# A change to a kernel

A Trainium2 kernel in raw Bass. Each change is traced through the code before it is run; then its result is given, and at the end why.

## The inputs

From the reference program:

~~~python
D_MODEL = 1024
BATCH = 1
SEQ = 512
DEPTH = 1
N_META = 16
HEAD_DIM = 64
SWA_Q_HEADS = D_MODEL // (2 * HEAD_DIM)
SWA_KV_HEADS = max(SWA_Q_HEADS // 4, 1)
SWA_GROUP = SWA_Q_HEADS // SWA_KV_HEADS
FOX_HEADS = D_MODEL // (2 * HEAD_DIM)
SWA_Q_W = SWA_Q_HEADS * HEAD_DIM
SWA_KV_W = SWA_KV_HEADS * HEAD_DIM
FOX_W = FOX_HEADS * HEAD_DIM
D_MIX = SWA_Q_W + FOX_W
OFF_QA = SWA_Q_W
OFF_KA = OFF_QA + SWA_KV_W
OFF_VA = OFF_KA + SWA_KV_W
OFF_QB = OFF_VA + FOX_W
OFF_KB = OFF_QB + FOX_W
OFF_VB = OFF_KB + FOX_W
D_PROJ = OFF_VB + FOX_HEADS
WINDOW = 128
BLOCK = 128
N_BUCKETS = 32
MAX_DISTANCE = 128
D_FF = -(-8 * D_MODEL // (3 * 256)) * 256
EPS = 1e-6
NEG_INF = -1e30
DEPTH_2 = 2
CONF_WIDTH = 512
CONF_KERNEL = 31
SC_WIDTH = 512
SC_KERNEL = 3
MLA_HEADS = 8
QK_NOPE = 64
QK_ROPE = 32
V_HEAD = 64
Q_LORA = 384
KV_LORA = 256
MLA_WIDTH = MLA_HEADS * V_HEAD
ROPE_THETA = 10000.0
Q_BLOCK = 128
N_BRANCH = 3
LN_EPS = 1e-5
RMS_EPS = 1e-6
ADA_SCALE = 0.5
def setup_inputs(seed=0):
    out = dict(first_inputs(seed))
    for name, value in second_inputs(seed + 1).items():
        if name != "x":
            out[name + "_2"] = value
    return out
def setup_inputs(seed=0):
    import zlib
    import numpy as np
    out = dict(_drawn_inputs(seed))
    spreads = {}
    factors = {'sinks': 8.0,
     'b_ada_2': 4.742,
     'conv_a_w_2': 3.335,
     'conv_a_b_2': 8.0,
     'ln_a_g_2': 8.0,
     'ln_a_b_2': 8.0,
     'w_a_out_2': 3.112,
     'q_norm_g_2': 8.0,
     'kv_norm_g_2': 8.0,
     'w_uq_2': 8.0,
     'w_ukv_2': 5.327,
     'w_c_out_2': 5.282}
    for name, (base, spread) in spreads.items():
        noise = np.random.default_rng([zlib.crc32(name.encode()), seed]).standard_normal(out[name].shape)
        drawn = base * np.exp(spread * noise) if base else spread * noise
        out[name] = __import__('jax').numpy.asarray(drawn.astype(out[name].dtype))
    for name, factor in factors.items():
        out[name] = (out[name] * factor).astype(out[name].dtype)
    return out
~~~

## The kernel

This version passes the check below. Parts that the changes do not touch are left out, as marked.

~~~python
import math
from contextlib import ExitStack
import numpy as np
import concourse.bass as bass
from concourse import mybir
ALU = mybir.AluOpType
ACT = mybir.ActivationFunctionType
AX = mybir.AxisListType
F32 = mybir.dt.float32
F32R = mybir.dt.float32r
I32 = mybir.dt.int32
P = 128
T = 512
NM = 16
D = 1024
KD = D // P
DH = 64
HEADS = 8
FF = 2816
KF = FF // P
NB = T // P
# ... lines 22 to 26 left out
MLA_SCALE = (64 + 32) ** -0.5
# ... lines 28 to 33 left out
S_IN, S_OUT, S_GU, S_DOWN = 0, 9, 13, 35
# ... lines 35 to 43 left out
V_LAG, V_LAB = V_CAB + KC, V_CAB + 2 * KC
# ... lines 45 to 51 left out
class Tally:
    def __init__(self, base=0):
        self.base, self.n = base, 0
    def add(self, k=1):
        self.n += k
    def val(self, extra=0):
        return self.base + (self.n + extra)
class Fills:
    def __init__(self, base0=0, base1=0):
        self.f = [Tally(base0), Tally(base1)]
    def take(self, b):
        self.f[b].add()
        return self.f[b].val()
class Chain:
    def __init__(self, eng, sem, base=0):
        self.eng, self.sem, self.base, self.n = eng, sem, base, 0
# ... lines 68 to 71 left out
    def need(self, mark):
        self.eng.wait_ge(self.sem, self.base + mark)
    def link(self, ins):
        self.need(self.mark(ins))
# ... lines 76 to 79 left out
SQ1, SQ2 = 4 * KD, 5 + 2 * KC + EARLY + KD
SPREADS1 = 4
# ... lines 82 to 100 stand in the diff
        t = i // KD
# ... lines 102 to 111 stand in the diff
        base = (nc.sbuf_base + 31) // 32 * 32
        at = [base]
        def sb_at(name, shape, dt, offset):
            assert offset + 4 * int(np.prod(shape[1:])) <= nc.sbuf_usable_end // 32 * 32, name
            return nc.alloc_sbuf_tensor_at(name, shape, dt, offset=offset)
        def sb(name, shape, dt=F32, offset=None):
            if offset is not None:
                at[0] = offset
            t = sb_at(name, shape, dt, at[0])
            at[0] += (4 * int(np.prod(shape[1:])) + 31) // 32 * 32
            return t
        def sem(name):
            return ctx.enter_context(nc.semaphore(name))
# ... lines 125 to 137 left out
        ident = sb("ident", [P, P])
        ones = sb("ones", [P, P])
        mask = sb("mask", [P, NM + 384 + P])
# ... lines 141 to 144 left out
        eps = sb("eps", [P, 2])
# ... lines 146 to 152 left out
        nmax = sb("nmax", [P, 4])
        rsum = sb("rsum", [P, 4])
        rinv = sb("rinv", [P, 4])
        esink = sb("esink", [P, 4])
# ... lines 157 to 159 left out
        warm = sb("warm", [P, 1])
        lnp = sb("lnp", [P, 4, KD])
        delta, var = rsum, rinv
        R0 = at[0]
        o_qb = at[0]
        Qb = sb("Qb", [P, HEADS, T])
# ... lines 166 to 174 stand in the diff
        oh = [t[:, :] for t in fox_h] + [Xh[:, 4 + i, :] for i in range(4)]
        ol = [t[:, :] for t in fox_l] + [Xl[:, 4 + i, :] for i in range(4)]
        o_b0 = at[0]
# ... lines 178 to 186 stand in the diff
        tabb_hi = sb("tabb_hi", [33, HEADS, P], F32R, offset=o_p)
        o_hot = at[0]
        onehot = sb("onehot", [33, ROW])
        onehot_r = sb_at("onehot_r", [33, ROW], F32R, o_hot)
# ... lines 191 to 201 left out
        sinkb = sb("sinkb", [P, 8])
        nsink = sb("nsink", [P, 8])
        tab = sb("tab", [33, 8])
        ntab = sb("ntab", [33, 8])
# ... lines 206 to 211 stand in the diff
        y = sb("y", [P, KD, T])
        act_h = sb("act_h", [P, 4, T], F32R)
# ... lines 214 to 255 left out
        ps = ctx.enter_context(nc.psum_tensor("ps", [P, 8 * T], F32))
        def bank(b, n=T, p0=0, p1=P, c0=0):
            return ps[p0:p1, b * T + c0:b * T + c0 + n]
        def vec(L, c):
            return vec2[:, bass.ds(L, 1), c]
        B_O, B_ST = 6, 7
# ... lines 262 to 272 left out
        tile_full = sem("tile_full")
        slot_done = sem("slot_done")
        bank_read = [sem("bank_read0"), sem("bank_read1")]
# ... lines 276 to 305 left out
        nsink_done = sem("nsink_done")
        va_copied = sem("va_copied")
# ... lines 308 to 313 stand in the diff
        brow_out = sem("brow_out")
        bias_in = sem("bias_in")
        s_full = sem("s_full")
        max_done = sem("max_done")
        exp_done = sem("exp_done")
        p_done = sem("p_done")
        t_full = sem("t_full")
        pt_done = sem("pt_done")
        pv_done = sem("pv_done")
        o_hi = sem("o_hi")
        o_lo = sem("o_lo")
# ... lines 325 to 358 left out
        def _(sp):
# ... lines 360 to 363 left out
            for g in range(N_SLOTS):
                if g >= NBUF:
                    sp.wait_ge(slot_done, g - NBUF + 1)
# ... lines 367 to 370 left out
            sp.wait_ge(out_done, 64)
        @block.gpsimd
# ... lines 373 to 378 stand in the diff
                pool.dma_start(view, a[src]).then_inc(consts_in, 16)
            pool.dma_start(bfb[:, :], a["b_forget"].partition_broadcast(P)).then_inc(consts_in, 16)
            pool.dma_start(sinkb[:, :], a["sinks"].partition_broadcast(P)).then_inc(consts_in, 16)
            pool.dma_start(pos[:, :], a["positions"].partition_broadcast(P)).then_inc(pos_in, 16)
            def add_up(n, norm, tiles):
# ... lines 384 to 387 left out
                pool.wait_ge(s0, c0)
                pool.wait_ge(s1, c1)
                nc.gpsimd.tensor_tensor(acc[:, :], first, second, ALU.add).then_inc(sq_added, 2)
# ... lines 391 to 394 left out
            def squares(k0, n, ready):
                return [(sq[:, (k0 + j) % 2, :], sq_ready, ready + (j + 1)) for j in range(n)]
            for i in range(2):
                heads = slice(HEADS // 2 * i, HEADS // 2 * (i + 1))
                pool.wait_ge(brow_done, heads.stop)
# ... lines 400 to 405 stand in the diff
            skew(bias0[:, :, 0:NM], ROW_W + P - 1 + P, NM)
            skew(bias0[:, :, NM:NM + P], P - 1 + P, P)
            skew(bias1[:, :, 0:NM], ROW_W + P - 1, NM)
            skew(bias1[:, :, NM:NM + 2 * P], P - 1, 2 * P)
            pool.wait_ge(cum_done, 2)
            pool.wait_ge(rows_out, 1)
            pool.dma_start(Kb[64:65, :, :], cum[:, :]).then_inc(aug_in, 16)
            pool.dma_start(Qb[65:66, :, :], ncum[:, NM:NM + T]).then_inc(aug_in, 16)
            pool.wait_ge(slot_done, S_OW + 1)
# ... lines 415 to 446 left out
        def _(pe):
            def wait_fill(fills, b):
                v = fills.f[b].val()
                if not (isinstance(v, int) and v == 0):
                    pe.wait_ge(bank_read[b], v)
                fills.take(b)
            def mm3(o_, whi, wlo, xhi, xlo, start, stop):
                nc.tensor.matmul(o_, whi, xhi, start=start, stop=False)
                nc.tensor.matmul(o_, whi, xlo, start=False, stop=False)
                return nc.tensor.matmul(o_, wlo, xhi, start=False, stop=stop)
# ... lines 457 to 459 left out
            def split_ready(g, part=3):
                pe.wait_ge(w_lo_done, 4 * g + part + 1)
            def w(g, c0, n=P):
                return w_hi[:, g % NBUF, c0:c0 + n], w_lo[:, g % NBUF, c0:c0 + n]
            def pair_tile(g, j, fills, xwait=None, xh=Xh[:, :, :], xl=Xl[:, :, :]):
                wait_fill(fills, j)
                for k in range(KD):
                    if xwait is not None:
                        pe.wait_ge(*xwait(k))
                    whi, wlo = w(g, k * 2 * P + j * P)
# ... lines 470 to 507 left out
            HALF = (NM + T) // 2
# ... lines 509 to 511 left out
            def keys_tile(g, j, first_row):
                wait_fill(fills, j)
                for k in range(KD):
                    if k == 4:
                        bias_row(first_row)
                    whi, wlo = w(g, k * 2 * P + j * P)
# ... lines 518 to 535 left out
            for k in range(KD):
                pe.wait_ge(lo_done, k + 1)
                split_ready(0, k // 2)
                for j in range(2):
                    whi, wlo = w(0, k * 2 * P + j * P)
# ... lines 541 to 569 left out
            pe.wait_ge(brow_done, HEADS)
            for b in range(2):
                pe.wait_ge(bank_read[b], fills.f[b].val())
            pe.wait_ge(v_read, 1)
            wait_fill(fills, 0)
            for g in (3, 4):
                split_ready(g)
                for t in range(NB):
                    for kk in range(4):
                        k = 4 * (g - 3) + kk
                        whi, wlo = w(g, kk * T, T)
# ... lines 581 to 583 left out
                    if g == 4:
                        last.then_inc(tile_full, 1)
                for kk in range(4):
                    k = 4 * (g - 3) + kk
                    whi, wlo = w(g, kk * T, T)
                    last = mm3(bank(0, T, 0, NM), Xh1[:, k, 0:NM], Xl1[:, k, 0:NM], whi, wlo, k == 0, k == KD - 1)
                last.then_inc(slot_done, 1)
                if g == 3:
# ... lines 592 to 595 left out
                    for t in range(NB):
                        last = nc.tensor.matmul(bank(B_ST, T - P * t, 0, 8, c0=P * t), ls[:, t, :],
                                                cum_tri[:, 0:T - P * t], start=False, stop=t == NB - 1)
                    last.then_inc(cum_full, 1)
            split_ready(5)
# ... lines 601 to 677 stand in the diff
            def dense(until):
                nonlocal done
                for i in range(done, until):
                    tile, k, n, g, j = dense_step(i)
                    if k == 0:
                        split_ready(g)
                        wait_fill(fills, tile % 2)
                    if g < S_OF:
                        whi, wlo = w(g, k * 2 * P + j * P)
                        xh, xl = Xh1[:, k, NM:NM + T], Xl1[:, k, NM:NM + T]
                    else:
                        if tile == Q2_TILES + QA_TILES:
                            pe.wait_ge(o_lo, k + 1)
                        whi, wlo = w(g, k * T + j * P)
                        xh, xl = oh[k], ol[k]
                    last = mm3(bank(tile % 2), whi, wlo, xh, xl, k == 0, k == n - 1)
# ... lines 694 to 708 stand in the diff
            for b in range(2):
                pe.wait_ge(bank_read[b], fills.f[b].val())
# ... lines 711 to 737 stand in the diff
                    pe.wait_ge(lo_done, ready + k + 1)
                    if norm is not None and k == KD - 1:
                        token_sums(norm, (norm + 1) * KD, (), B_ST)
                    for i in range(4):
# ... lines 742 to 745 left out
                        whi, wlo = w(g + i // 2, k * 2 * P + i % 2 * P)
                        last = mm3(bank(b0 + i), whi, wlo, Xh[:, k, :], Xl[:, k, :], k == 0, k == KD - 1)
                        if k == KD - 1:
                            last.then_inc(tile_full if i % 2 == 0 else slot_done, 1)
# ... lines 750 to 758 left out
            for g in range(S_GU + 2, S_DOWN):
                split_ready(g)
                for j in range(2):
                    pe.wait_ge(bank_read[j], fills.f[j].val(-1))
                    fills.take(j)
                    for k in range(KD):
                        whi, wlo = w(g, k * 2 * P + j * P)
                        last = mm3(bank(2 * ((g - S_GU) % 2) + j), whi, wlo, Xh[:, k, :], Xl[:, k, :],
                                   k == 0, k == KD - 1)
                    last.then_inc(tile_full if j == 0 else slot_done, 1)
# ... lines 769 to 775 left out
            def down_slot(q):
                g = S_DOWN + q
                split_ready(g)
                def product(kk, j):
                    r = 2 * (q % 2) + kk
                    whi, wlo = w(g, kk * D + j * P)
# ... lines 782 to 808 left out
            for L in range(LAYERS):
                fills = Fills(FILL1[0] + FILL2 * L, FILL1[1] + FILL2 * L)
                G = SLOTS1 + SLOTS2 * L
# ... lines 812 to 818 left out
                for j in range(2):
                    fills.f[j].add(2)
                    for k in range(KD):
                        whi, wlo = w(G + 2, k * 2 * P + j * P)
# ... lines 823 to 829 left out
                for s in range(2):
# ... lines 831 to 834 left out
                    for j in range(4):
                        wait_fill(fills, j % 2)
                        for k in range(3):
                            whi, wlo = w(g, k * 4 * P + j * P)
# ... lines 839 to 913 left out
                for s in range(4):
                    g = G + (L_WO + s)
                    split_ready(g)
                    for j in range(2):
                        wait_fill(fills, j)
                        for k in range(KD):
# ... lines 920 to 923 left out
                            whi, wlo = w(g, k * 2 * P + j * P)
# ... lines 925 to 951 left out
        def _(sc):
            def act_(o_, i_, f, **kw):
                return nc.scalar.activation(o_, i_, f, **kw)
            def slot_hi(g, part=None):
                if g >= N_SLOTS:
                    return
                sc.wait_ge(w_landed[g % NBUF], 16 * (g // NBUF + 1))
                if g >= NBUF:
                    sc.wait_ge(slot_done, g - NBUF + 1)
                c = slice(0, SLOT) if part is None else slice(part * SLOT // 4, (part + 1) * SLOT // 4)
                last = act_(w_hi[:, g % NBUF, c], w_raw[:, g % NBUF, c], ACT.Copy)
                last.then_inc(w_hi_done, 4 if part is None else 1)
# ... lines 964 to 973 left out
            def full(tf, g, last):
                if last:
                    sc.wait_ge(slot_done, g + 1)
                else:
                    tf.add()
                    sc.wait_ge(tile_full, tf.val())
# ... lines 980 to 985 left out
            def bias_row(hd):
                sc.wait_ge(brow_full, hd + 1)
                act_(brow[:, hd, 0:ROW_W], bank(4, ROW_W), ACT.Copy)
                act_(brow[:, hd, ROW_W:ROW], bank(5, ROW_M), ACT.Copy).then_inc(brow_done, 1)
            def token_root(norm, b):
                sc.wait_ge(sum_full, norm + 1)
                act_(rs[:, :], bank(b, NB), ACT.Sqrt, bias=eps[:, 0:1]).then_inc(rt_done, 1)
            sc.wait_ge(init_done, 1)
            act_(warm[:, :], eps[:, 0:1], ACT.Sqrt)
            for j in range(KD):
                sc.wait_ge(x_in[j // 2], 16)
                square(h[:, j, :], j, j)
                if j == 1:
                    sc.wait_ge(meta_in, 32)
                    act_(sqm[:, :, :], metaT[:, :, :], ACT.Square, scale=D ** -0.5).then_inc(meta_sq, 1)
                    act_(wf_hi[:, :, :], wf[:, :, :], ACT.Copy).then_inc(wf_ready, 1)
                if j == 5:
                    sc.wait_ge(meta_full, 1)
                    act_(Rm[:, :], bank(B_O, NM), ACT.Sqrt, bias=eps[:, 0:1]).then_inc(meta_rt, 1)
            slot_hi(0, 0)
            token_root(0, B_ST)
            for part in range(1, 4):
                slot_hi(0, part)
            for j in range(KD):
                hi(Xh1[:, j, :], j, j, Xf1[:, j, :])
# ... lines 1011 to 1018 stand in the diff
            slot_hi(2)
            sc.wait_ge(logits_full, 1)
            act_(cum[:, 0:HALF], bank(B_O, HALF, 0, 8), ACT.Copy)
            act_(cum[:, HALF:2 * HALF], bank(B_ST, HALF, 0, 8), ACT.Copy).then_inc(logits_read, 1)
# ... lines 1023 to 1040 left out
            act_(fa[:, :, :], fa[:, :, :], ACT.Exp, scale=-1.0).then_inc(act_own, 1)
            sc.wait_ge(act_own, 2)
            act_(fa[:, :, :], fa[:, :, :], ACT.Ln, bias=ones[:, 0:1]).then_inc(f_log, 1)
# ... lines 1044 to 1054 left out
            sc.wait_ge(slot_done, 5)
            act_(Vm[0:NM, P:P + T], bank(0, T, 0, NM), ACT.Copy).then_inc(bank_read[0], 1)
            def queries_read(hd0, b):
                for e in range(2):
                    last = act_(Qb[0:DH, hd0 + e, :], bank(b, T, DH * e, DH * (e + 1)), ACT.Copy, scale=-0.125)
                last.then_inc(bank_read[b], 1)
            slot_hi(6)
            sc.wait_ge(rows_out, 1)
# ... lines 1063 to 1094 stand in the diff
            def dense_read(t):
                last = t % 2 == 1 if t < Q2_TILES + QA_TILES else (t - Q2_TILES - QA_TILES) % 4 == 3
                g = S_Q2 + t // 2 if t < Q2_TILES + QA_TILES else S_OF + (t - Q2_TILES - QA_TILES) // 4
# ... lines 1098 to 1100 left out
                elif t < Q2_TILES + QA_TILES:
                    act_(Qa[:, t - Q2_TILES, :], bank(t % 2), ACT.Copy, scale=-0.125).then_inc(bank_read[t % 2], 1)
# ... lines 1103 to 1119 stand in the diff
                for j in range(4):
                    full(tf, s, j == 3)
                    n = 4 * (s - S_OW) + j
# ... lines 1123 to 1137 left out
            act_(R[:, :], bank(B_O), ACT.Copy).then_inc(r_copied, 1)
            sc.wait_ge(c_in, 16)
            act_(cact[:, :], cact[:, :], ACT.Silu).then_inc(cact_done, 1)
            def down_hi(q):
                if q >= 2:
                    sc.wait_ge(slot_done, q + (S_DOWN - 1))
                for kk in range(2):
                    act_(act_h[:, 2 * (q % 2) + kk, :], act[:, 2 * q + kk, :], ACT.Copy).then_inc(ah_done, 1)
# ... lines 1146 to 1174 left out
            for L in range(LAYERS):
                G = SLOTS1 + SLOTS2 * L
# ... lines 1177 to 1214 left out
                for j in range(4):
                    full(tf, G + L_UKV, False)
                    for e in range(2):
                        last = act_(K[0:DH, 2 * j + e, :], bank(j % 2, T, DH * e, DH * (e + 1)), ACT.Copy,
                                    scale=-MLA_SCALE)
# ... lines 1220 to 1323 left out
        def _(ve):
            own = Chain(ve, dve_own)
            def tt(o_, a_, b_, op):
                return nc.vector.tensor_tensor(o_, a_, b_, op)
            def ts(o_, a_, s1, s2, op0, op1=None):
                return nc.vector.tensor_scalar(o_, a_, s1, s2, op0, op1) if op1 is not None else \
                    nc.vector.tensor_scalar(o_, a_, s1, s2, op0)
            def stt(o_, a_, s_, b_, op0, op1):
                return nc.vector.scalar_tensor_tensor(o_, a_, s_, b_, op0, op1)
            def slot_lo(g, part=None):
                if g >= N_SLOTS:
                    return
                ve.wait_ge(w_hi_done, 4 * g + (4 if part is None else part + 1))
                c = slice(0, SLOT) if part is None else slice(part * SLOT // 4, (part + 1) * SLOT // 4)
                last = tt(w_lo[:, g % NBUF, c], w_raw[:, g % NBUF, c], w_hi[:, g % NBUF, c], ALU.subtract)
                last.then_inc(w_lo_done, 4 if part is None else 1)
# ... lines 1340 to 1410 left out
            for hd in range(HEADS):
                t = ts(tabb_hi[:, hd, :], ones[0:33, :], ntab[:, hd:hd + 1], None, ALU.mult)
            own.link(t)
            for hd in range(HEADS):
                last = stt(tabb_lo[:, hd, :], ones[0:33, :], ntab[:, hd:hd + 1], tabb_hi[:, hd, :],
# ... lines 1416 to 1421 stand in the diff
            ts(nsink[:, :], sinkb[:, :], -1.0, None, ALU.mult).then_inc(nsink_done, 1)
            slot_lo(2)
            nc.vector.memset(Kb[64:66, :, :], 1.0)
            slot_lo(3)
# ... lines 1426 to 1429 left out
            tt(fx[0:NM, NB, :], bank(B_O, 8, 0, NM, c0=32 + 8 * NB), bfb[0:NM, :], ALU.add).then_inc(f_biased, 1)
# ... lines 1431 to 1443 left out
            own.link(ts(ang, ang, ropec[:, 2:3], 3.1415925, ALU.add, ALU.min))
            ts(ang, ang, -3.1415925, None, ALU.max).then_inc(ang_done, 1)
            ve.wait_ge(cum_full, 1)
            nc.vector.tensor_copy(cum[:, 0:NM], bank(B_O, NM, 0, 8))
# ... lines 1448 to 1454 stand in the diff
                ve.wait_ge(tile_full, 1 + 3 + t)
                nc.vector.tensor_copy(V[:, t, P:P + T], bank(2 + t)).then_inc(v_read, 1)
            ve.wait_ge(rope_done, 1)
# ... lines 1458 to 1509 stand in the diff
            def raw_rest(j):
                ve.wait_ge(hi_done, KD + j + 1)
# ... lines 1512 to 1612 left out
            for L in range(LAYERS):
                own = Chain(ve, dve_own, OWN1 + OWN2 * L)
                tf = Tally(TF1 + TF2 * L)
                G = SLOTS1 + SLOTS2 * L
# ... lines 1617 to 1893 left out
    def pair(w, a, b):
        slots.append(_slot([_tile(w, a), _tile(w, b)]))
# ... lines 1896 to 1909 left out
    for r0 in (0, 512):
# ... lines 1911 to 1999 left out
~~~

## The check

Each version is built for the chip and then run in the instruction-level simulator with its race detector on. The run must end, and the outputs must be finite and agree with the reference within bounds. A version can fail by a data race, a semaphore race, a deadlock, NaN or inf, wrong values, a read of memory that it has not written, or a refusal by the build. The simulator fills memory that was never written with NaN and refuses most reads of bytes that still belong to an earlier tile. The race detector takes semaphore waits and drains, with what follows from them, as order. Queue order serves between TensorE's matmuls and transposes, except in the row-tile case below; on another engine it does not order a compute instruction's write after an earlier compute instruction's read, whatever the distance. It also counts as data races, when nothing orders them, two engines on one PSUM bank and 32-partition quadrant, reads included; two matmuls from different row tiles of one tiling mode into one bank and quadrant; and two Pool instructions in which different Q7 cores both read or both write the same 16 partitions, the cores being counted from each operand's start partition. A wait on an engine's compute instruction covers its earlier compute instructions. Most reads of SBUF or PSUM bytes last written under another tensor's name are refused, padding included.

## Change 1, to the kernel above

~~~diff
--- before.py
+++ after.py
@@ -82,19 +82,20 @@
 SQUARES2 = 5 + KC + KD
 NORM1, NORM2 = 4, 6
 SP1, SP2 = 2 * KD, KD + 5 + 3 * KC + KD
-OWN1, OWN2 = 166, 196
-UNITS = 2 * HEADS * NB
+OWN1, OWN2 = 134, 196
+BATCHES = 2 * HEADS * 2
+FOX_BATCHES = BATCHES // 2
 S_Q2, S_QA, S_OF, S_OW = 6, 7, 9, 11
 Q2_TILES, QA_TILES, OF_TILES = 2, 4, 8
 DENSE_STEPS = KD * (Q2_TILES + QA_TILES) + 4 * OF_TILES
-FIRST_STEPS = 4
-def dense_until(u):
+FIRST_STEPS = 7
+def dense_until(j):
     q2 = KD * Q2_TILES
-    if u < 0:
+    if j < 0:
         return FIRST_STEPS
-    if u < 12:
-        return FIRST_STEPS + (u + 1) * (q2 - FIRST_STEPS) // 12
-    return q2 + -(-(u - 11) * (DENSE_STEPS - q2) // (UNITS - 12))
+    if j < 6:
+        return FIRST_STEPS + (j + 1) * (q2 - FIRST_STEPS) // 6
+    return q2 + -(-(j - 5) * (DENSE_STEPS - q2) // (BATCHES - 6))
 def dense_step(i):
     n1 = KD * (Q2_TILES + QA_TILES)
     if i < n1:
@@ -102,10 +103,28 @@
         return t, i % KD, KD, S_Q2 + t // 2, t % 2
     t = (i - n1) // 4
     return Q2_TILES + QA_TILES + t, (i - n1) % 4, 4, S_OF + t // 4, t % 4
-def tiles_ended(u):
-    return [dense_step(i)[0] for i in range(dense_until(u - 1), dense_until(u))
+def tiles_ended(j):
+    return [dense_step(i)[0] for i in range(dense_until(j - 1), dense_until(j))
             if dense_step(i)[1] == dense_step(i)[2] - 1]
-SPLITS = {u0 + 2 * k: (g, k) for u0, g in ((1, 7), (9, 8), (18, 9), (31, 10), (44, 11), (55, 12)) for k in range(4)}
+SPLITS = {j0 + k: (g, k) for j0, g in ((0, 7), (4, 8), (9, 9), (15, 10), (22, 11), (27, 12)) for k in range(4)}
+def batch_blocks(j):
+    if j < FOX_BATCHES:
+        return (0, 3) if j % 2 == 0 else (1, 2)
+    return (0, 1) if j % 2 == 0 else (2, 3)
+def batch_keys(j, b):
+    return NM + P * (b + 1 if j < FOX_BATCHES else min(b, 1) + 1)
+def batch_columns(j):
+    first, second = batch_blocks(j)
+    n1, n2 = batch_keys(j, first), batch_keys(j, second)
+    c2 = T - NM if j < FOX_BATCHES and second == 3 else T
+    return ((first, n1, 0, 0), (second, n2, c2, n1))
+def batch_turned(j):
+    first, second = batch_blocks(j)
+    if j >= FOX_BATCHES:
+        return ((0, 0), (1, 0), (1, 1)) if second == 1 else ((2, 1), (2, 2), (3, 2), (3, 3))
+    if second == 3:
+        return ((0, 0), (3, 0), (3, 1), (3, 2), (3, 3))
+    return ((1, 0), (2, 0), (1, 1), (2, 1), (2, 2))
 def program(nc, a, out):
     ctx = ExitStack()
     with ctx:
@@ -166,9 +185,10 @@
         Qa = sb("Qa", [P, 4, T])
         o_kb = at[0]
         Kb = sb("Kb", [P, HEADS, NM + T])
-        Ka = sb("Ka", [P, NM + T])
+        o_ka = at[0]
+        at[0] += 4 * (NM + T)
         V = sb("V", [P, NB, 640])
-        Vm = sb("Vm", [NM, 640])
+        Vm = sb("Vm", [P, 640])
         y1 = sb_at("y1", [P, KD, T], F32, o_qb)
         fox_h = [sb_at(f"fox_h{i}", [P, T], F32R, o_kb + 8 * (NM + T) * i) for i in range(4)]
         fox_l = [sb_at(f"fox_l{i}", [P, T], F32R, o_kb + 8 * (NM + T) * i + 4 * T) for i in range(4)]
@@ -178,9 +198,9 @@
         bias0 = sb("bias0", [P, HEADS, NM + P])
         bias1 = sb("bias1", [P, HEADS, NM + 2 * P])
         o_p = at[0]
-        Pr = sb("Pr", [P, 3, NM + T])
-        PT = sb("PT", [P, NB, T])
-        PTm = sb("PTm", [NM, T])
+        Pr = sb("Pr", [P, 2, 2 * NM + 5 * P])
+        PT = sb("PT", [P, 2, 5 * P])
+        PTm = sb("PTm", [P, 2, 2 * P], offset=o_p + 15040)
         o_end = at[0]
         brow = sb_at("brow", [P, HEADS, ROW], F32, o_qb)
         assert 4 * HEADS * ROW <= 4 * (HEADS + 4) * T
@@ -206,6 +226,7 @@
         fx = sb("fx", [P, NB + 1, 8])
         fa = sb("fa", [P, NB + 1, 8])
         ls = sb("ls", [P, NB + 1, 8])
+        Ka = [sb_at("Ka0", [P, NM + T], F32, o_ka), sb("Ka1", [P, NM + T])]
         cum = sb("cum", [8, NM + T], offset=o_p + 10816)
         ncum = sb("ncum", [8, NM + T], offset=o_p + 10816 + 2112)
         act = sb("act", [P, KF, T], offset=R0)
@@ -308,6 +329,9 @@
         va_turned = sem("va_turned")
         v_read = sem("v_read")
         rows_out = sem("rows_out")
+        pads_zero = sem("pads_zero")
+        rows_zero = sem("rows_zero")
+        sink_done = sem("sink_done")
         tabb_done = sem("tabb_done")
         brow_full = sem("brow_full")
         brow_done = sem("brow_done")
@@ -373,6 +397,10 @@
         def _(pool):
             pool.dma_start(ident[:, :], a["ident"]).then_inc(first_in, 16)
             pool.dma_start(vec1[:, :], a["vec1"]).then_inc(first_in, 16)
+            for i, pad in enumerate((Vm[:, :], PTm[:, :, :], Ka[0][DH:P, :], Ka[1][0:DH, :], Kb[DH:P, :, :])):
+                if i:
+                    pool.wait_ge(pads_zero, i)
+                nc.gpsimd.memset(pad, 0.0).then_inc(pads_zero, 1)
             pool.wait_ge(x_in[3], 16)
             for dst, src in ((mask, "mask"), (vec2, "vec2"), (ropec, "ropec"), (cum_tri, "cum_tri")):
                 view = dst[:, :, :] if len(dst.shape) == 3 else dst[:, :]
@@ -400,6 +428,7 @@
                 pool.dma_start(scratch[heads, 0:P * ROW].rearrange("h (p r) -> p h r", r=ROW), brow[:, heads, :]
                                ).then_inc(brow_out, 16)
             pool.wait_ge(brow_out, 32)
+            nc.gpsimd.memset(Qb[DH:P, :, :], 0.0).then_inc(rows_zero, 1)
             def skew(dst, c0, n):
                 src = scratch[:, c0:c0 + P * (ROW - 1)].rearrange("h (p r) -> p h r", r=ROW - 1)[:, :, 0:n]
                 pool.dma_start(dst, src).then_inc(bias_in, 16)
@@ -601,77 +630,74 @@
             for j in range(2):
                 pair_tile(5, j, fills, None, Xh1[:, :, NM:NM + T], Xl1[:, :, NM:NM + T]
                           ).then_inc(tile_full if j == 0 else slot_done, 1)
-            def score_banks(u):
-                return 2 + 2 * (u % 2)
-            def fox_scores(u):
-                hd, b = u // NB, u % NB
-                c = score_banks(u)
-                q = Qb[0:66, hd, b * P:(b + 1) * P]
-                if b < 3:
-                    n = NM + P * (b + 1)
-                    return nc.tensor.matmul(bank(c + 1, n), q, Kb[0:66, hd, 0:n], start=True, stop=True)
-                nc.tensor.matmul(bank(c, NM, c0=T - NM), q, Kb[0:66, hd, 0:NM], start=True, stop=True)
-                return nc.tensor.matmul(bank(c + 1), q, Kb[0:66, hd, NM:NM + T], start=True, stop=True)
-            def swa_head(u):
-                i = (u - UNITS // 2) // NB
-                return i // 2, i % 2
-            def swa_scores(u):
-                i, kv = swa_head(u)
-                b = u % NB
-                c = score_banks(u)
-                r = slice(kv * DH, (kv + 1) * DH)
-                q = Qa[r, i, b * P:(b + 1) * P]
-                if b < 2:
-                    n = NM + P * (b + 1)
-                    return nc.tensor.matmul(bank(c + 1, n), q, Ka[r, 0:n], start=True, stop=True)
-                nc.tensor.matmul(bank(c + 1, NM), q, Ka[r, 0:NM], start=True, stop=True)
-                return nc.tensor.matmul(bank(c + 1, 2 * P, c0=NM), q, Ka[r, NM + P * (b - 1):NM + P * (b + 1)],
-                                        start=True, stop=True)
-            def scores(u):
-                if u >= 2:
-                    pe.wait_ge(pt_done, u - 1)
-                if u == UNITS // 4:
+            def buffer(j, c0, n, p1=P):
+                return ps[0:p1, 2 * T * (1 + j % 2) + c0:2 * T * (1 + j % 2) + c0 + n]
+            def fox_scores(j):
+                hd = j // 2
+                for b, n, c0, _ in batch_columns(j):
+                    q = Qb[:, hd, b * P:(b + 1) * P]
+                    if b == 3:
+                        nc.tensor.matmul(buffer(j, c0, NM), q, Kb[:, hd, 0:NM], start=True, stop=True)
+                        last = nc.tensor.matmul(buffer(j, T, T), q, Kb[:, hd, NM:NM + T], start=True, stop=True)
+                    else:
+                        last = nc.tensor.matmul(buffer(j, c0, n), q, Kb[:, hd, 0:n], start=True, stop=True)
+                return last
+            def swa_scores(j):
+                i, kv = (j - FOX_BATCHES) // 4, (j - FOX_BATCHES) // 2 % 2
+                for b, n, c0, _ in batch_columns(j):
+                    q = Qa[:, i, b * P:(b + 1) * P]
+                    if b < 2:
+                        last = nc.tensor.matmul(buffer(j, c0, n), q, Ka[kv][:, 0:n], start=True, stop=True)
+                    else:
+                        nc.tensor.matmul(buffer(j, c0, NM), q, Ka[kv][:, 0:NM], start=True, stop=True)
+                        last = nc.tensor.matmul(buffer(j, c0 + NM, 2 * P), q,
+                                                Ka[kv][:, NM + P * (b - 1):NM + P * (b + 1)], start=True, stop=True)
+                return last
+            def scores(j):
+                if j >= 2:
+                    pe.wait_ge(pt_done, j - 1)
+                if j == FOX_BATCHES // 2:
                     for b in range(2):
                         pe.wait_ge(bank_read[b], q2_fills[b])
-                if u >= UNITS // 2 and u % (2 * NB) == 0:
-                    i = (u - UNITS // 2) // (2 * NB)
+                if j >= FOX_BATCHES and j % 4 == 0:
+                    i = (j - FOX_BATCHES) // 4
                     pe.wait_ge(bank_read[i % 2], qa_fills[i])
-                (fox_scores if u < UNITS // 2 else swa_scores)(u).then_inc(s_full, 1)
-            def transposes(u):
-                b = u % NB
-                c = score_banks(u)
-                n = b + 1 if u < UNITS // 2 else min(b, 1) + 1
-                pe.wait_ge(p_done, u + 1)
-                nc.tensor.transpose(bank(c, P, 0, NM), Pr[:, u % 3, 0:NM], ident[:, :])
-                for k in range(n):
-                    last = nc.tensor.transpose(bank(c + 1, P, c0=P * k), Pr[:, u % 3, NM + P * k:NM + P * (k + 1)],
-                                               ident[:, :])
+                (fox_scores if j < FOX_BATCHES else swa_scores)(j).then_inc(s_full, 1)
+            def transposes(j):
+                pe.wait_ge(p_done, j + 1)
+                units = batch_columns(j)
+                for i, (_, _, _, r0) in enumerate(units):
+                    nc.tensor.transpose(buffer(j, P * i, P, NM), Pr[:, j % 2, r0:r0 + NM], ident[:, :])
+                r0_of = {b: r0 for b, _, _, r0 in units}
+                for m_, (b, k) in enumerate(batch_turned(j)):
+                    kk = k if j < FOX_BATCHES else k - max(b - 1, 0)
+                    c = r0_of[b] + NM + P * kk
+                    last = nc.tensor.transpose(buffer(j, 2 * P + P * m_, P), Pr[:, j % 2, c:c + P], ident[:, :])
                 last.then_inc(t_full, 1)
-            def out_block(hd, b):
+            def values(j):
+                hd = j // 2
+                if hd >= 4 and hd % 2 == 0 and j % 2 == 0:
+                    pe.wait_ge(o_lo, hd // 2 - 1)
+                pe.wait_ge(pt_done, j + 1)
                 e = hd % 2
-                return bank(B_O + hd // 2 % 2, P, DH * e, DH * (e + 1), c0=P * b)
-            def fox_pv(hd, b):
-                cols = slice(P + DH * hd, P + DH * (hd + 1))
-                o_ = out_block(hd, b)
-                q = slice(P * b, P * (b + 1))
-                nc.tensor.matmul(o_, Vm[0:NM, cols], PTm[0:NM, q], start=True, stop=False)
-                for k in range(b + 1):
-                    last = nc.tensor.matmul(o_, V[:, k, cols], PT[:, k, q], start=False, stop=k == b)
-                return last
-            def swa_pv(hd, b):
-                cols = slice(DH * (hd % 2), DH * (hd % 2 + 1))
-                o_ = out_block(hd, b)
-                q = slice(P * b, P * (b + 1))
-                nc.tensor.matmul(o_, Vm[0:NM, cols], PTm[0:NM, q], start=True, stop=False)
-                if b:
-                    nc.tensor.matmul(o_, V[:, b - 1, cols], PT[:, 0, q], start=False, stop=False)
-                return nc.tensor.matmul(o_, V[:, b, cols], PT[:, min(b, 1), q], start=False, stop=True)
-            def values(u):
-                hd, b = u // NB, u % NB
-                if hd >= 4 and hd % 2 == 0 and b == 0:
-                    pe.wait_ge(o_lo, hd // 2 - 1)
-                pe.wait_ge(pt_done, u + 1)
-                (fox_pv if hd < HEADS else swa_pv)(hd, b).then_inc(pv_done, 1)
+                cols = slice(P + DH * hd, P + DH * (hd + 1)) if hd < HEADS else slice(DH * e, DH * (e + 1))
+                head = bank(B_O + hd // 2 % 2, T, DH * e, DH * (e + 1)).rearrange("p (b q) -> p b q", b=NB)
+                first, second = batch_blocks(j)
+                both = head[:, first:second + 1:second - first, :]
+                def pair(x):
+                    return x.rearrange("p (b q) -> p b q", b=2)
+                nc.tensor.matmul(both, Vm[:, cols], pair(PTm[:, j % 2, :]), start=True, stop=False)
+                turned = batch_turned(j)
+                m_ = 0
+                while m_ < len(turned):
+                    b, k = turned[m_]
+                    n = 2 if m_ + 1 < len(turned) and turned[m_ + 1][1] == k else 1
+                    moving = PT[:, j % 2, P * m_:P * (m_ + n)]
+                    m_ += n
+                    last = nc.tensor.matmul(both if n == 2 else head[:, b, :], V[:, k, cols],
+                                            pair(moving) if n == 2 else moving,
+                                            start=False, stop=m_ == len(turned))
+                last.then_inc(pv_done, 1)
             q2_fills = [fills.f[b].val(1) for b in range(2)]
             qa_fills = [fills.f[i % 2].val(2 + i // 2) for i in range(QA_TILES)]
             done = 0
@@ -694,15 +720,16 @@
                     if k == n - 1:
                         last.then_inc(slot_done if j == (1 if g < S_OF else 3) else tile_full, 1)
                 done = until
-            def window_step(k):
+            def window_step(k, tiles):
                 pe.wait_ge(o_lo, 4 + k + 1)
-                for j in range(2):
-                    if k == 0:
+                for j in tiles:
+                    if k == 0 and j < 2:
                         wait_fill(fills, j)
                     whi, wlo = w(S_OW, k * T + j * P)
                     last = mm3(bank(j), whi, wlo, oh[4 + k], ol[4 + k], k == 0, k == 3)
                     if k == 3:
-                        last.then_inc(tile_full, 1)
+                        last.then_inc(slot_done if j == 3 else tile_full, 1)
+            pe.wait_ge(pads_zero, 5)
             pe.wait_ge(cum_done, 2)
             pe.wait_ge(aug_in, 32)
             pe.wait_ge(v_read, 1 + NB)
@@ -711,27 +738,31 @@
             scores(0)
             scores(1)
             dense(dense_until(-1))
-            for u in range(UNITS):
-                transposes(u)
-                dense(dense_until(u))
-                if u + 2 < UNITS:
-                    scores(u + 2)
-                if u == UNITS - 1:
+            for j in range(BATCHES):
+                transposes(j)
+                dense(dense_until(j))
+                if j + 2 < BATCHES:
+                    scores(j + 2)
+                if j == BATCHES - 1:
                     split_ready(S_OW)
-                    window_step(0)
-                    window_step(1)
-                values(u)
+                    window_step(0, (0, 1))
+                    window_step(1, (0, 1))
+                values(j)
             assert done == DENSE_STEPS
-            window_step(2)
-            window_step(3)
-            for g in range(S_OW, S_GU):
-                split_ready(g)
-                for j in range(2 if g == S_OW else 0, 4):
-                    wait_fill(fills, j % 2)
-                    for k in range(4):
-                        whi, wlo = w(g, k * T + j * P)
-                        last = mm3(bank(j % 2), whi, wlo, oh[4 + k], ol[4 + k], k == 0, k == 3)
-                    last.then_inc(slot_done if j == 3 else tile_full, 1)
+            window_step(2, (0, 1))
+            for k in range(3):
+                window_step(k, (2, 3))
+            window_step(3, range(4))
+            for j in range(2):
+                fills.f[j].add(1)
+            split_ready(S_OW + 1)
+            for j in range(4):
+                pe.wait_ge(bank_read[j % 2], fills.f[j % 2].val(-1))
+                fills.take(j % 2)
+                for k in range(4):
+                    whi, wlo = w(S_OW + 1, k * T + j * P)
+                    last = mm3(bank(j), whi, wlo, oh[4 + k], ol[4 + k], k == 0, k == 3)
+                last.then_inc(slot_done if j == 3 else tile_full, 1)
             def two_slots(g, ready, b0, norm=None):
                 split_ready(g)
                 for k in range(KD):
@@ -1011,8 +1042,12 @@
             slot_hi(1)
             HALF = (NM + T) // 2
             full(tf, 0, False)
-            act_(Ka[:, 0:HALF], bank(0, HALF), ACT.Copy)
-            act_(Ka[:, HALF:2 * HALF], bank(1, HALF), ACT.Copy).then_inc(bank_read[0], 1)
+            sc.wait_ge(pads_zero, 5)
+            for kv in range(2):
+                r = slice(DH * kv, DH * (kv + 1))
+                act_(Ka[kv][r, 0:HALF], bank(0, HALF, DH * kv, DH * (kv + 1)), ACT.Copy)
+                last = act_(Ka[kv][r, HALF:2 * HALF], bank(1, HALF, DH * kv, DH * (kv + 1)), ACT.Copy)
+            last.then_inc(bank_read[0], 1)
             full(tf, 0, True)
             act_(va[:, 0:HALF], bank(2, HALF), ACT.Copy).then_inc(bank_read[1], 1)
             act_(va[:, HALF:2 * HALF], bank(3, HALF), ACT.Copy).then_inc(va_copied, 1)
@@ -1063,32 +1098,30 @@
             for j in range(2):
                 full(tf, 5, j == 1)
                 queries_read(2 * j, j)
-            def exp_unit(u):
-                b, k = u % NB, u % 4
-                swa = u >= UNITS // 2
-                n = NM + P * ((min(b, 1) if swa else b) + 1)
-                c0 = (3 + 2 * (u % 2)) * T - (NM if not swa and b == 3 else 0)
-                sc.wait_ge(max_done, u + 1)
-                if u >= 3:
-                    sc.wait_ge(t_full, u - 2)
-                act_(Pr[:, u % 3, 0:n], ps[:, c0:c0 + n], ACT.Exp, scale=-1.0, bias=nmax[:, k:k + 1],
-                     accum_out=rsum[:, k:k + 1]).then_inc(exp_done, 1)
-                if swa:
-                    i = (u - UNITS // 2) // NB
+            def exps(j):
+                k0 = 2 * (j % 2)
+                base = 2 * T * (1 + j % 2)
+                sc.wait_ge(max_done, j + 1)
+                if j >= 2:
+                    sc.wait_ge(t_full, j - 1)
+                if j >= FOX_BATCHES:
+                    i = (j - FOX_BATCHES) // 2
                     hs = i // 2 + 4 * (i % 2)
-                    act_(esink[:, k:k + 1], nmax[:, k:k + 1], ACT.Exp, bias=sinkb[:, hs:hs + 1]).then_inc(exp_done, 1)
-            def pt_unit(u):
-                b = u % NB
-                c = 2 + 2 * (u % 2)
-                n = b + 1 if u < UNITS // 2 else min(b, 1) + 1
-                sc.wait_ge(t_full, u + 1)
-                if u >= NB:
-                    sc.wait_ge(pv_done, u - NB + 1)
-                act_(PT[:, 0:n, b * P:(b + 1) * P],
-                     bank(c + 1, P * n).rearrange("p (k q) -> p k q", k=n), ACT.Copy)
-                act_(PTm[0:NM, b * P:(b + 1) * P], bank(c, P, 0, NM), ACT.Copy).then_inc(pt_done, 1)
+                    act_(esink[:, k0:k0 + 2], nmax[:, k0:k0 + 2], ACT.Exp, bias=sinkb[:, hs:hs + 1]
+                         ).then_inc(sink_done, 1)
+                for i, (_, n, c0, r0) in enumerate(batch_columns(j)):
+                    act_(Pr[:, j % 2, r0:r0 + n], ps[:, base + c0:base + c0 + n], ACT.Exp, scale=-1.0,
+                         bias=nmax[:, k0 + i:k0 + i + 1], accum_out=rsum[:, k0 + i:k0 + i + 1]).then_inc(exp_done, 1)
+            def turned_copy(j):
+                c = 2 * T * (1 + j % 2)
+                n = P * len(batch_turned(j))
+                sc.wait_ge(t_full, j + 1)
+                if j >= 2:
+                    sc.wait_ge(pv_done, j - 1)
+                act_(PT[:, j % 2, 0:n], ps[:, c + 2 * P:c + 2 * P + n], ACT.Copy)
+                act_(PTm[0:NM, j % 2, :], ps[0:NM, c:c + 2 * P], ACT.Copy).then_inc(pt_done, 1)
             def out_hi(i):
-                sc.wait_ge(pv_done, 2 * NB * (i + 1))
+                sc.wait_ge(pv_done, 4 * (i + 1))
                 if i == 4:
                     sc.wait_ge(slot_done, S_OF)
                 act_(oh[i], bank(B_O + i % 2), ACT.Copy).then_inc(o_hi, 1)
@@ -1103,17 +1136,18 @@
                 else:
                     act_(y1[:, t - Q2_TILES - QA_TILES, :], bank(t % 2), ACT.Copy).then_inc(bank_read[t % 2], 1)
             sc.wait_ge(aug_in, 32)
-            exp_unit(0)
-            for u in range(UNITS):
-                if u + 1 < UNITS:
-                    exp_unit(u + 1)
-                pt_unit(u)
-                for t in tiles_ended(u):
+            act_(warm[:, :], eps[:, 0:1], ACT.Exp)
+            exps(0)
+            for j in range(BATCHES):
+                if j + 1 < BATCHES:
+                    exps(j + 1)
+                turned_copy(j)
+                for t in tiles_ended(j):
                     dense_read(t)
-                if u in SPLITS:
-                    slot_hi(*SPLITS[u])
-                if u % (2 * NB) == 1 and u > 1:
-                    out_hi(u // (2 * NB) - 1)
+                if j in SPLITS:
+                    slot_hi(*SPLITS[j])
+                if j % 4 == 0 and j:
+                    out_hi(j // 4 - 1)
             out_hi(7)
             act_(warm[:, :], eps[:, 0:1], ACT.Sqrt)
             for s in range(S_OW, S_GU):
@@ -1416,6 +1450,7 @@
                            ALU.mult, ALU.subtract)
             last.then_inc(tabb_done, 1)
             ve.wait_ge(va_turned, 1)
+            ve.wait_ge(pads_zero, 5)
             nc.vector.tensor_copy(V[:, :, 0:P], bank(4).rearrange("p (k q) -> p k q", k=NB))
             nc.vector.tensor_copy(Vm[0:NM, 0:P], bank(5, P, 0, NM)).then_inc(v_read, 1)
             ve.wait_ge(consts_in, 16 * N_CONST)
@@ -1448,7 +1483,7 @@
             own.link(nc.vector.tensor_copy(cum[:, NM:NM + T], bank(B_ST, T, 0, 8)))
             ts(ncum[:, 0:NM], cum[:, 0:NM], -1.0, None, ALU.mult).then_inc(cum_done, 1)
             ts(ncum[:, NM:NM + T], cum[:, NM:NM + T], -1.0, None, ALU.mult).then_inc(cum_done, 1)
-            ve.wait_ge(brow_out, 32)
+            ve.wait_ge(rows_zero, 1)
             nc.vector.memset(Qb[64:66, :, :], 1.0).then_inc(rows_out, 1)
             for t in range(NB):
                 tf.add()
@@ -1458,52 +1493,59 @@
             own.link(ts(rope_q[:, :], rope_q[:, :], ropec[:, 3:4], None, ALU.mult))
             nc.vector.memset(rope_q[0:DH, :], 1.0).then_inc(ada_done, 1)
             slot_lo(6)
-            def max_unit(u):
-                b, k = u % NB, u % 4
-                if u < UNITS // 2:
-                    n, first = NM + P * (b + 1), 3e38
-                    add = mask[:, 384 - P * b:384 - P * b + n]
-                else:
-                    i = (u - UNITS // 2) // NB
-                    hs = i // 2 + 4 * (i % 2)
-                    n = NM + P * (min(b, 1) + 1)
-                    add = (bias1 if b else bias0)[:, hs, :]
-                    first = nsink[:, hs:hs + 1]
-                c0 = (3 + 2 * (u % 2)) * T - (NM if u < UNITS // 2 and b == 3 else 0)
-                ve.wait_ge(s_full, u + 1)
-                nc.vector.tensor_tensor_reduce(ps[:, c0:c0 + n], ps[:, c0:c0 + n], add, 1.0, first, ALU.add, ALU.min,
-                                               nmax[:, k:k + 1]).then_inc(max_done, 1)
-            def norm_unit(u):
-                b, k = u % NB, u % 4
-                swa = u >= UNITS // 2
-                n = NM + P * ((min(b, 1) if swa else b) + 1)
-                ve.wait_ge(exp_done, UNITS // 2 + 2 * (u + 1 - UNITS // 2) if swa else u + 1)
-                if swa:
-                    own.link(tt(rsum[:, k:k + 1], rsum[:, k:k + 1], esink[:, k:k + 1], ALU.add))
-                own.link(nc.vector.reciprocal(rinv[:, k:k + 1], rsum[:, k:k + 1]))
-                ts(Pr[:, u % 3, 0:n], Pr[:, u % 3, 0:n], rinv[:, k:k + 1], None, ALU.mult).then_inc(p_done, 1)
+            def maxima(j):
+                k0 = 2 * (j % 2)
+                base = 2 * T * (1 + j % 2)
+                ve.wait_ge(s_full, j + 1)
+                for i, (b, n, c0, _) in enumerate(batch_columns(j)):
+                    if j < FOX_BATCHES:
+                        add, first = mask[:, 384 - P * b:384 - P * b + n], 3e38
+                    else:
+                        hd = (j - FOX_BATCHES) // 2
+                        hs = hd // 2 + 4 * (hd % 2)
+                        add, first = (bias1 if b else bias0)[:, hs, :], nsink[:, hs:hs + 1]
+                    s = ps[:, base + c0:base + c0 + n]
+                    last = nc.vector.tensor_tensor_reduce(s, s, add, 1.0, first, ALU.add, ALU.min,
+                                                          nmax[:, k0 + i:k0 + i + 1])
+                last.then_inc(max_done, 1)
+            def normed(j):
+                k0 = 2 * (j % 2)
+                k = slice(k0, k0 + 2)
+                if j >= FOX_BATCHES:
+                    ve.wait_ge(exp_done, 2 * j + 2)
+                    ve.wait_ge(sink_done, j - FOX_BATCHES + 1)
+                    own.link(tt(rsum[:, k], rsum[:, k], esink[:, k], ALU.add))
+                    own.link(nc.vector.reciprocal(rinv[:, k], rsum[:, k]))
+                for i, (_, n, _, r0) in enumerate(batch_columns(j)):
+                    c = slice(k0 + i, k0 + i + 1)
+                    if j < FOX_BATCHES:
+                        ve.wait_ge(exp_done, 2 * j + i + 1)
+                        own.link(nc.vector.reciprocal(rinv[:, c], rsum[:, c]))
+                    p = Pr[:, j % 2, r0:r0 + n]
+                    last = ts(p, p, rinv[:, c], None, ALU.mult)
+                last.then_inc(p_done, 1)
             def out_lo(i):
                 ve.wait_ge(o_hi, i + 1)
                 tt(ol[i], bank(B_O + i % 2), oh[i], ALU.subtract).then_inc(o_lo, 1)
-            max_unit(0)
-            for u in range(UNITS):
-                norm_unit(u)
-                if u + 1 == UNITS // 2:
+            maxima(0)
+            for j in range(BATCHES):
+                normed(j)
+                if j + 1 == FOX_BATCHES:
                     ve.wait_ge(bias_in, 64)
                     ve.wait_ge(nsink_done, 1)
-                if u + 1 < UNITS:
-                    max_unit(u + 1)
-                if u in SPLITS:
-                    slot_lo(*SPLITS[u])
-                if u % (2 * NB) == 3 and u > 3:
-                    out_lo(u // (2 * NB) - 1)
+                if j + 1 < BATCHES:
+                    maxima(j + 1)
+                if j in SPLITS:
+                    slot_lo(*SPLITS[j])
+                if j % 4 == 1 and j > 4:
+                    out_lo(j // 4 - 1)
             out_lo(7)
             tf.n = TF1 - (KD - 1) - KF - (S_GU - S_OW) * 3
             for s in range(S_OW, S_GU):
                 for j in range(4):
                     full(tf, s, j == 3)
                     n = 4 * (s - S_OW) + j
-                    tt(y1[:, n, :], bank(j % 2), y1[:, n, :], ALU.add).then_inc(bank_read[j % 2], 1)
+                    tt(y1[:, n, :], bank(j), y1[:, n, :], ALU.add).then_inc(bank_read[j % 2], 1)
                     if n == 2:
                         slot_lo(S_GU)
             slot_lo(S_GU + 1)
~~~

### Trace

1. Hunks in order.
- Constants: `OWN1` 166→134; 64 units become `BATCHES`=32 of two blocks; new `dense_until`, `SPLITS`, `batch_*`.
- `Ka` becomes `Ka0` (at `o_ka`) and `Ka1`; `Vm`, `PTm` grow to 128 partitions; `Pr` [P,2,672], `PT` [P,2,640], `PTm` at `o_p+15040`.
- New semaphores `pads_zero`, `rows_zero`, `sink_done`.
- Pool: five pad memsets; a `Qb[DH:P]` memset after `brow_out`.
- PE: scores and transposes in `buffer(j)` (banks 2-3 or 4-5), full-K matmuls, paired `values`; window tiles in banks 0-3.
- ScalarE: split `Ka` copies, `exps`, `turned_copy`, a `warm` Exp.
- VectorE: waits on `pads_zero`, `rows_zero`; `maxima`, `normed`; final add reads `bank(j)`.

2. `OWN1`. Old links: 32 fox + 64 window = 96. New: 2×16 fox + 2×16 window = 64. The difference is 32, and 166−32 = 134. It agrees.

3. Layout. `Pr` takes 5376 bytes and `PT` 5120, ending at `o_p+10496`, below `cum` at 10816. `ncum` starts at 12928 and ends at 15040, where `PTm` starts; `PTm` ends at 17088. The old end was 6336+8192+2048 = 16576, so `o_end` grows by 512. `Ka1` (2112 bytes) follows `ls`. The sizes between `onehot` and `ls` are left out, so whether it ends below `cum`, or overlaps `Pr`/`PT`, cannot be summed.

4. Pad memsets. Each waits `pads_zero` ≥ i, so the five are chained. ScalarE (`Ka` copies), VectorE (`V`, `Vm`) and PE wait for 5. Is `nc.vector.memset(Kb[64:66], 1.0)` after the Pool zeroing? It follows `ve.wait_ge(pads_zero, 5)` on the same queue. The `Qb[DH:P]` memset follows `pool.wait_ge(brow_out, 32)`, so the `brow` reads are finished; `ve.wait_ge(rows_zero, 1)` puts rows 64:66 after it, and the `Qb[65:66]` DMA waits `rows_out`. With rows 66:128 zero in `Qb` and `Kb`, the K=128 product equals the old K=66 one. `Ka0` has rows 64:128 zero, `Ka1` rows 0:64, which selects the right head of `Qa`.

5. Score columns. Fox even: block 0 has n=144 at 0; block 3 has meta at 496..512 and keys at 512..1024, `r0`=144, ending at 672. Fox odd: 272 at 0, 400 at 512, `Pr` ends at 672. Window: 144/272 or 272/272. No matmul crosses a bank, each is a single `start=True, stop=True`. Transposes: meta at 0..256, up to five blocks at 256..896, each 128-aligned inside a bank. `turned_copy` reads 256..256+n.

6. Buffer reuse. `scores(j)` waits `pt_done` ≥ j−1, which is `turned_copy(j-2)`, same parity. `transposes(j)` waits `p_done` j+1, which follows both exps through `exp_done` 2j+2. `exps(j)` waits `t_full` j−1 before rewriting `Pr[j%2]`. `turned_copy(j)` waits `pv_done` j−1 before rewriting `PT[j%2]`. `maxima(j+2)` rewrites `nmax` after `normed(j+1)`, whose `exp_done` wait covers `exps(j)` and its `esink` read. `rsum` and `esink` are rewritten by `exps(j+2)` after `max_done` j+3, issued after `normed(j)`. `rinv` is rewritten in `normed(j+2)` after `exp_done`, which follows `t_full` j+1 and so `p_done` j+1. All closed.

7. Cycles in the batch loop. ScalarE `exps(j+1)` needs `maxima(j+1)`, which needs `normed(j)` and `scores(j+1)`, issued in PE trip j−1 after `pt_done` j. `values(8)` needs `o_lo` 1: `out_lo(0)` at j=5, `out_hi(0)` at j=4 with `pv_done` 4 from `values(3)`. `values(16)` needs 3, given at j=13. `window_step(1)` at j=31 needs `o_lo` 6, from j=25; `window_step(2)` needs 7, from j=29.

8. Dense pacing, `DENSE_STEPS`=80. `dense_until`: 7, 8, 10, 11, 13, 14, 16 at j=5; then 16+⌈64(j−5)/26⌉, giving 80 at j=31. Slot 7 (step 16) starts at j=6, split by j=3. Slot 8 (step 32) at j=12, split by 7. Slot 9 (step 48): j=17 gives 46, j=18 gives 48, so j=19, split by 12; it needs `o_lo` 1..4, the last from j=17. Slot 10 (step 64): j=24 gives 63, so j=25, split by 18. Slot 11 is split at 22..25 and 12 at 27..30; with three buffers they need `slot_done` 9 (j=18) and 10 (j=25), both met. `NBUF` is left out. `scores(8)` is issued at j=6, after the Q2 tiles end at j=5. `scores(16)` at j=14 needs step 23 (j=8); `scores(28)` at j=26 needs step 47 (j=18). `out_hi(4)` at j=20 waits `slot_done` 9 and comes after `scores(15)`, the last `Kb` read. No deadlock appears.

9. `values` accumulation. `both` steps over blocks (0,3), (1,2), (0,1), (2,3). The first matmul has `start=True` and writes both blocks; the later ones add where bits are set. Per the Trainium skill, "PSUM — Partial Sum Buffer", the flag clears bits over bank × written quadrants and leaves data, so the previous batch's finished blocks survive. Turned orders: (0,0),(3,0) pair, then singles; (1,0),(2,0), (1,1),(2,1), (2,2); window (0,0),(1,0), (1,1); and (2,1), (2,2)+(3,2), (3,3). The `kk` mapping gives block 3: k=2→0, k=3→1. `PTm` and `Vm` rows 16:128 are zero. Values are consistent.

10. Window tail. `window_step(k, (2,3))` writes banks 2, 3 with no fill wait. Their last readers are `turned_copy(30)`, covered by `pt_done` 32 in `values(31)`. Fills: let F be the count before; `wait_fill` makes F+1, `add(1)` F+2. Slot 12, j=0,1 wait `val(-1)` = F+1, the read of tiles 0, 1 in banks 0, 1; j=2,3 wait F+2, the read of banks 2, 3. VectorE increments in that order. The totals are unchanged, and so are the `tile_full`/`slot_done` counts (three and one). ScalarE's loop body over these slots is left out.

11. The added `act_(warm[:, :], eps[:, 0:1], ACT.Exp)`. It writes `warm`, which the opening `act_(warm, ..., ACT.Sqrt)` and the one after `out_hi(7)` also write. Is the earlier write ordered before it? ScalarE waits on `act_own` 2 in between, and a wait on its instruction covers earlier ones. Before the later Sqrt, ScalarE has waited `max_done` j+1, which follows `exp_done` from instructions after this one. Closed on both sides.

12. ScalarE pairs without a wait: `esink` and the two exps write disjoint bytes; the `Ka` copies are disjoint. Two engines on one bank: VectorE works on buffer j+1 only after `normed(j)` and `scores(j+1)`, while ScalarE's `turned_copy(j)` uses the other buffer. Both maxima finish before `max_done`, so ScalarE never overlaps them.

13. Early pads against aliases. `PTm` is zeroed at the start, and its rows 16:128 are first read in `values(0)`. Any tensor from `tabb_hi` to `Ka1` overlapping `o_p+15040` to 17088 would overwrite it under another name. `cum` is placed at an explicit offset after `Ka1`, and the intervening sizes are left out. Likewise any alias of `Kb`, `Vm` or `Ka0` during the first norm is not printed.

14. Weighing. No printed line gives a certain fault. The riskiest new access is slot 12 rewriting banks 2-3, closed by `pe.wait_ge(bank_read[j % 2], fills.f[j % 2].val(-1))`; next is the `Qb` pad, closed by `rows_zero`. The remaining risk is the position of `Ka1` and the early pads against unprinted aliases, and the strided matmul output at build. The forecast is a pass.

Verdict before the run: it passes the check (chance of passing: 62 in 100).

### Result

The version passed the check. It also gave the right result on a Trainium2 chip.

## Why change 1 passed

A near version failed with a data race:

~~~text
RaceCondition: Serialization hazard (Pool instruction with Q7 core 4 writing SBUF partitions 64-79 then Pool instruction with Q7 core 0 writing SBUF partitions 64-79): the earlier instruction is Pool instruction #8 and engine Pool is only synchronized with Pool instructions through #4 when the current instruction issues; two Q7 cores both reading, or both writing, the same 16 SBUF partitions at the same time can corrupt data and hang the Pool engine (seen on trn2 hardware). Make the Pool engine wait for the earlier instruction's completion before it issues the current one.
Earlier instruction:
[cut]
~~~

From that version to this one:

~~~diff
--- before.py
+++ after.py
@@ -398,5 +398,7 @@
             pool.dma_start(ident[:, :], a["ident"]).then_inc(first_in, 16)
             pool.dma_start(vec1[:, :], a["vec1"]).then_inc(first_in, 16)
-            for pad in (Vm[:, :], PTm[:, :, :], Ka[0][DH:P, :], Ka[1][0:DH, :], Kb[DH:P, :, :]):
+            for i, pad in enumerate((Vm[:, :], PTm[:, :, :], Ka[0][DH:P, :], Ka[1][0:DH, :], Kb[DH:P, :, :])):
+                if i:
+                    pool.wait_ge(pads_zero, i)
                 nc.gpsimd.memset(pad, 0.0).then_inc(pads_zero, 1)
             pool.wait_ge(x_in[3], 16)
~~~

The most fragile place is the five pad memsets on Pool. They write disjoint tensors, so no data dependency orders them. The deciding rule comes from the check's terms and the message: two Pool instructions race when different Q7 cores write the same 16 partitions, cores counted from the operand's start partition. `Vm[:, :]` and `PTm[:, :, :]` start at 0, so core 4 writes partitions 64-79; `Ka[0][DH:P, :]` and `Kb[DH:P, :, :]` start at 64, so core 0 does. That matches "core 4 ... then ... core 0" in the message; the pair is likely `Vm` or `PTm` followed by `Ka[0][DH:P, :]`.

The near version issued the memsets back to back. Here `pool.wait_ge(pads_zero, i)` makes each one after the first wait for its predecessor's completion. The later `Qb[DH:P, :, :]` memset needs no wait on `Kb`'s, since both start at 64, and the wait for 4 already covers `Vm` and `PTm`.

The Trainium skill, "GPSIMD Engine Reference", agrees that consecutive Pool instructions are no barrier between cores. The near version on a chip: not run.

The trace in hindsight. Step 4 decided it: "the five are chained" is the line that separates the two versions. It never named the Q7 core hazard that the chain prevents, nor tested the `Qb` memset for it, and step 14 ranked slot 12 and the `Qb` pad as riskiest instead. Step 8 ties `out_hi(4)` to the last `Kb` read, but `oh[4]` is `Xh[:, 4, :]`; of the `oh` tiles, those that alias `Kb` are `oh[0]` to `oh[3]`, guarded by `pv_done` 4(i+1). Steps 3, 10 and 13 rested on left-out lines, and step 8 assumed three weight buffers. The result settles `Ka1`'s position, the pad aliases and the strided matmul output.

To carry over. When a change adds consecutive Pool instructions that both read or both write the same partitions from different start partitions, check for a wait or an explicit drain that covers the earlier one's completion, even if the tensors are disjoint.
